# A change to a kernel

A Trainium2 kernel in raw Bass. Each change is traced through the code before it is run; then its result is given, and at the end why.

## The inputs

From the reference program:

~~~python
D_MODEL = 1024
BATCH = 1
SEQ = 1024
DEPTH = 1
DEC_BATCH = 1
DEC_SEQ = 64
PAST_LEN = 256
CHUNK = 64
D_MIX = D_MODEL
HEAD_DIM = 64
N_HEADS = (D_MIX // 2) // HEAD_DIM
N_KV_HEADS = 2
WINDOW = 128
N_PREV_CHUNKS = WINDOW // CHUNK
C_CONV = D_MIX - N_HEADS * HEAD_DIM
CONV_WIDTH = 31
N_GROUPS = 4
EXPERTS_PER_GROUP = 8
N_EXPERTS = N_GROUPS * EXPERTS_PER_GROUP
TOP_K = 2
D_EXPERT = D_MODEL // 2
PLE_DIM = 256
MOE_BLOCK = 128
EPS = 1e-6
Q_W = N_HEADS * HEAD_DIM
KV_W = N_KV_HEADS * HEAD_DIM
D_IN = Q_W + 2 * KV_W + 2 * C_CONV
IN_SPLITS = (Q_W, Q_W + KV_W, Q_W + 2 * KV_W, Q_W + 2 * KV_W + C_CONV)
kernel_name = 'hybrid_swa_conformer_hmoe_stream_step'
~~~

The reference program's inputs, by name, type and shape:

~~~text
x_prompt: float32 [1, 1024, 1024]
x_sample: float32 [1, 64, 1024]
p_prompt: float32 [1, 1, 1024, 256]
p_sample: float32 [1, 1, 64, 256]
cache_k: float32 [1, 1, 128, 2, 64]
cache_v: float32 [1, 1, 128, 2, 64]
state_conv: float32 [1, 1, 30, 512]
g_mix: float32 [1, 1024]
w_in: float32 [1, 1024, 1792]
g_q: float32 [1, 64]
g_k: float32 [1, 64]
sinks: float32 [1, 8]
w_dw: float32 [1, 31, 512]
b_dw: float32 [1, 512]
g_cn: float32 [1, 512]
b_cn: float32 [1, 512]
w_pw: float32 [1, 512, 512]
b_pw: float32 [1, 512]
g_oa: float32 [1, 512]
g_oc: float32 [1, 512]
w_out: float32 [1, 1024, 1024]
g_ffn: float32 [1, 1024]
w_coarse: float32 [1, 1024, 4]
b_coarse: float32 [1, 4]
w_fine: float32 [1, 4, 1024, 8]
b_fine: float32 [1, 4, 8]
w_e_gate: float32 [1, 32, 1024, 512]
w_e_up: float32 [1, 32, 1024, 512]
w_e_down: float32 [1, 32, 512, 1024]
g_ple: float32 [1, 1024]
w_ple_gate: float32 [1, 1024, 1024]
w_ple_proj: float32 [1, 256, 1024]
~~~

## The kernel

This version passes the check below. Parts that the changes do not touch are left out, as marked.

~~~python
from contextlib import ExitStack
import concourse.bass as bass
from concourse import mybir
ALU = mybir.AluOpType
ACT = mybir.ActivationFunctionType
AX = mybir.AxisListType
F32 = mybir.dt.float32
F32R = mybir.dt.float32r
BF16 = mybir.dt.bfloat16
I32 = mybir.dt.int32
P = 128
D = 1024
SEQ, SAMPLE = 1024, 64
TOKENS = SEQ + SAMPLE
NT = SEQ // P + 1
TS = NT - 1
KD = D // P
HD = 64
NH, NKV = 8, 2
QW, KVW = NH * HD, NKV * HD
C = 512
KC = C // P
TAPS = 31
# ... lines 24 to 26 left out
NG, EPG = 4, 8
NE = NG * EPG
# ... lines 29 to 37 left out
SPANS = ((0, 4), (4, 4), (8, 1))
UW = HALO + SEQ + HALO + SAMPLE
U_SAMPLE = HALO + SEQ
SPLIT_JOBS = 13
def rows_of(t):
    return P if t < TS else SAMPLE
def build_step(nc, a, o):
    ctx = ExitStack()
    with ctx:
        def sem(name):
            return ctx.enter_context(nc.semaphore(name))
        CONST, B_SIZE = 1524, 8576
        RAW_MOE = 6 * CH
# ... lines 51 to 54 left out
        ps = ctx.enter_context(nc.psum_tensor("ps", [P, 8, 512], F32))
        top = [0]
        def take(n):
            v = mem[:, top[0]:top[0] + n]
            top[0] += n
            return v
        def bank(b, n=512):
            return ps[:, b, 0:n]
# ... lines 63 to 66 left out
        lnh = take(KC * 2).rearrange("p (c j) -> p c j", c=KC)
# ... lines 68 to 79 left out
        neghalf = take(12)
        ssx, rsx = take(NT), take(NT)
# ... lines 82 to 88 left out
        ss1, r1 = take(1), take(1)
        assert top[0] <= CONST, top[0]
        top[0] = CONST
        R = take(NT * D).rearrange("p (t n) -> p t n", t=NT)
# ... lines 93 to 101 left out
        B0 = top[0] = A0 + RAW_MOE
        xb = [take(D) for _ in range(2)]
        gmix = take(D)
        gqk = take(QW + KVW)
        bias = take(NH * 2 * P).rearrange("p (h k) -> p h k", h=NH)
# ... lines 107 to 111 left out
        top[0] = B0 + 2 * D
        scr = take(2 * C)
        bpw, goc = take(C), take(C)
        gffn = take(D)
        hb = [take(D) for _ in range(2)]
        hT = take(D)
        junk3 = take(C // 2)
        assert top[0] <= B0 + B_SIZE
# ... lines 120 to 126 stand in the diff
        rev8, thr8 = take(8), take(8)
# ... lines 128 to 134 stand in the diff
        prod = take(NT * NE)
# ... lines 136 to 143 left out
        tmp48 = take(NBLK)
# ... lines 145 to 150 stand in the diff
        th = take(DE)
        y = take(D)
# ... lines 153 to 155 left out
        top[0] = A0
# ... lines 157 to 160 left out
        gple = xs[0]
# ... lines 162 to 177 left out
        s_wlv = sem("weights_lo_vector")
# ... lines 179 to 185 stand in the diff
        s_z = sem("projected")
# ... lines 187 to 192 left out
        s_conv = sem("conv_ops")
        s_zero = sem("conv_pad_zero")
        s_sq = sem("qk_squared")
        s_v = sem("v_copied")
        s_ssq = sem("qk_sums")
        s_r10 = sem("qk_rstd")
        s_zev = sem("qk_scaled")
# ... lines 200 to 215 left out
        s_ones = sem("ones_made")
        s_cs = sem("conv_sums")
# ... lines 218 to 220 left out
        s_cve = sem("conv_variance")
        s_crs = sem("conv_rstd")
        s_cdg = sem("conv_rstd_diagonal")
        s_cbc = sem("conv_rstd_spread")
        s_cn = sem("conv_scaled")
        s_cth = sem("conv_tanh")
        s_cy = sem("conv_half_normed")
        s_c2 = sem("conv_swished")
        s_ch = sem("swish_hi")
        s_cl = sem("swish_lo")
# ... lines 231 to 233 left out
        s_c3s = sem("pointwise_sum_squares")
        s_c3r = sem("pointwise_rstd")
# ... lines 236 to 238 left out
        s_hs = sem("h_sum_squares")
# ... lines 240 to 255 left out
        s_g = [sem("gathered_0"), sem("gathered_1")]
        s_idx = sem("slot_indices")
        s_idx0 = sem("first_indices")
        s_xst = sem("slots_transposed")
        s_xsh = sem("slots_hi")
        s_xsl = sem("slots_lo")
# ... lines 262 to 272 left out
        g_idx, g_gath, g_use = sem("ovf_indices"), sem("ovf_gathered"), sem("ovf_chunk_used")
# ... lines 274 to 277 left out
        s_gp = sem("ple_inputs_in")
# ... lines 279 to 310 left out
        J_QKV, J_PW, J_OUT = 4, 8, 9
# ... lines 312 to 328 left out
        def mixer_hi(eng, j):
            buffer, signal, count = chunk_buffer(j)
            eng.wait_ge(signal, 16 * count)
            region_free(eng, j)
            n, at = chunk_size(j), mixer_chunks[j][1]
            nc.scalar.activation(whl[:, 0, at:at + n].rearrange("p (a n) -> p a n", n=C), buffer, ACT.Copy).then_inc(s_whi, 1)
# ... lines 335 to 357 left out
        def extra_blocks(eng, count, block_of):
# ... lines 359 to 361 left out
            with eng.If(count > 2):
# ... lines 363 to 377 stand in the diff
                        src = uT[:, c, base + j:base + j + w].rearrange("p (t n) -> p t n", n=P)
                        acc = R[:, t0:t0 + nt, C + c * P:C + (c + 1) * P]
                        if j == 0:
                            if c == 0:
                                eng.wait_ge(s_uT, t0 + nt)
# ... lines 383 to 385 left out
                        else:
                            eng.wait_ge(s_conv, n - channels + 1)
# ... lines 388 to 391 left out
        def span_view(i, c):
            t0, nt = SPANS[i]
            return R[:, t0:t0 + nt, C + c * P:C + (c + 1) * P]
        def by_tile(v, i):
            nt = SPANS[i][1]
            return v[:, 0:nt * P].rearrange("p (t n) -> p t n", n=P)
# ... lines 398 to 401 left out
        def _(sp):
# ... lines 403 to 410 left out
            def load_chunk(j):
                buffer, signal, _ = chunk_buffer(j)
# ... lines 413 to 521 left out
            sp.dma_start(wproj.rearrange("p (k n) -> p k n", k=2), a["w_ple_proj"][0].rearrange("(k p) n -> p k n", p=P)).then_inc(s_gp, 16)
# ... lines 523 to 529 left out
                    sp.dma_start(gbuf[c % 3].rearrange("p (k n) -> p k n", k=4 if c < 4 else 2), expert_chunk(e, c)).then_inc(g_raw[c % 3], 16)
# ... lines 531 to 537 stand in the diff
                if t < NT:
                    r = rows_of(t)
                    if t >= 3:
# ... lines 541 to 546 stand in the diff
                    sp.dma_start(pin[t % 2][0:r], src).then_inc(s_p[t % 2], 16)
# ... lines 548 to 556 left out
        def _(pool):
            last_pow = []
            def rstd(dst, src, scale, signal, count):
                n = dst.shape[1]
                if last_pow:
                    pool.wait_ge(*last_pow)
                last_pow[:] = (signal, count)
                link(pool, "pool", nc.gpsimd.tensor_scalar(ms[:, 0:n], src, scale, EPS, ALU.mult, ALU.add))
                nc.gpsimd.tensor_tensor(dst, ms[:, 0:n], neghalf[:, 0:n], ALU.pow).then_inc(signal, 1)
# ... lines 566 to 570 left out
            nc.gpsimd.memset(R[:, TS, C:2 * C], 0.0).then_inc(s_zero, 1)
            nc.gpsimd.iota(bias[:, 0, :], [[-1, 2 * P]], base=P, channel_multiplier=1,
                           allow_small_or_imprecise_dtypes=True).then_inc(s_const, 1)
            def pool_chunk(j):
                mixer_lo(pool, nc.gpsimd, s_wlp, j, lo_cut(j), chunk_size(j))
            for t in range(NT):
                pool.wait_ge(s_ss, t + 1)
                rstd(rsx[:, t:t + 1], ssx[:, t:t + 1], 1.0 / D, s_rs, t + 1)
# ... lines 579 to 584 stand in the diff
            acc = R[:, TS, C:2 * C].rearrange("p (c n) -> p c n", c=KC)[:, :, 0:SAMPLE]
# ... lines 586 to 596 left out
            def channel_tap(j, half):
                t0 = SPANS[1][0] + 2 * half
                acc2 = R[:, t0:t0 + 2, C + (KC - 1) * P:C + KC * P]
                src = uT[:, KC - 1, t0 * P + j:(t0 + 2) * P + j].rearrange("p (t n) -> p t n", n=P)
# ... lines 601 to 614 left out
            for t in range(NT + 1):
                if t >= 1:
                    pool.wait_ge(s_osq, t)
                    pool.wait_ge(s_o, t - 1)
                    rstd(r1, ss1, 1.0 / C, s_ors, t)
# ... lines 620 to 637 stand in the diff
                pool.wait_ge(s_h, t)
                rstd(r1, ss1, 1.0 / D, s_hr, t + 1)
# ... lines 640 to 649 left out
            for c in range(4):
                pool.wait_ge(s_mhi, c + 1)
                for first, last, signal in ((0, LOV, s_mlv), (LOV, CH, s_mlp)):
# ... lines 653 to 661 stand in the diff
                pool.sem_inc(s_go, 1)
            def gather(b, signal):
                nc.gpsimd.indirect_dma_start(out=xs[b], out_offset=None, in_=H,
                                             in_offset=bass.IndirectOffsetOnAxis(ap=idxg_cur[b].bitcast(I32), axis=0),
                                             bounds_check=TOKENS - 1, oob_is_err=False).then_inc(signal, 16)
# ... lines 667 to 674 left out
            for e in range(2):
                link(pool, "pool", nc.gpsimd.tensor_copy(idxg_cur[e].bitcast(I32), col(idx_gather, e).bitcast(I32)))
# ... lines 677 to 685 stand in the diff
                for b in range(2):
                    e = e0 + b
                    pool.wait_ge(s_xst, e + 1)
                    pool.wait_ge(s_g[b], 8 * e0 + 16)
# ... lines 690 to 702 left out
            pool.wait_ge(s_g[0], 16 * (NE // 2 + 1))
            pool.wait_ge(s_g[1], 16 * (NE // 2 + 1))
            pool.wait_ge(s_sc_d, 16 * (NE + 1))
            pool.wait_ge(s_xst, NE + 1)
            def ovf_block(j):
                nc.gpsimd.tensor_copy(idxg_cur[0].bitcast(I32), col(idx_gather, j + NE).bitcast(I32)).then_inc(g_idx, 1)
# ... lines 709 to 717 stand in the diff
                pool.wait_ge(g_scat, 16 * j + 16)
                passed()
# ... lines 720 to 726 left out
        def _(act):
            def square_sum(src, junk, out, signal):
                nc.scalar.activation(junk, src, ACT.Square, accum_out=out).then_inc(signal, 1)
            def junk_of(v, n):
                return v.bitcast(BF16)[:, 0:n]
# ... lines 732 to 743 left out
            nc.scalar.activation(uT[:, :, U_SAMPLE:U_SAMPLE + HALO], ps[:, 7, 0:KC * HALO].rearrange("p (c n) -> p c n", c=KC),
                                 ACT.Copy).then_inc(s_stt, 1)
            nc.scalar.activation(kcache[0:HD, :], ps[0:HD, 7, KC * HALO:KC * HALO + NKV * P], ACT.Copy).then_inc(s_stt, 1)
            nc.scalar.activation(convw.rearrange("p c j -> p (c j)"), ps[:, 7, TAPS_AT:TAPS_AT + KC * CROWS], ACT.Copy).then_inc(s_stt, 1)
            nc.scalar.activation(lnh, ps[:, 7, TAPS_AT:TAPS_AT + KC * CROWS].rearrange("p (c j) -> p c j", c=KC)[:, :, TAPS + 1:CROWS],
                                 ACT.Copy, scale=0.5).then_inc(s_stt, 1)
# ... lines 750 to 752 left out
            mixer_hi(act, 2)
            mixer_hi(act, 3)
# ... lines 755 to 760 stand in the diff
                if t == NT - 1:
# ... lines 762 to 769 left out
                nc.scalar.activation(pT[:, 0:C], bank(zb + 1), ACT.Tanh, scale=0.5).then_inc(s_th, 1)
# ... lines 771 to 801 left out
            for t in range(NT + 1):
# ... lines 803 to 806 left out
                if t < NT:
                    act.wait_ge(s_qkt, t + 1)
                    nc.scalar.activation(qT[0:HD, :], banks2(4)[0:HD, :], ACT.Copy).then_inc(s_qT, 1)
                    src = ps[0:HD, 6, 0:NKV * P].rearrange("p (g k) -> p g k", g=NKV)
# ... lines 811 to 822 left out
                if t >= 1:
                    act.wait_ge(s_oe, t)
                    act.wait_ge(s_ors, t - 1)
                    square_sum(R[:, t - 1, 0:QW], junk_of(u2, QW), ss1, s_osq)
                if t + 1 < NT:
# ... lines 828 to 835 stand in the diff
            for i in range(3):
                for c in range(KC):
                    act.wait_ge(s_c1, KC * i + c + 1)
                    n = SPANS[i][1] * P
                    nc.scalar.activation(by_tile(c_sq[i][:, c * n:(c + 1) * n], i), span_view(i, c), ACT.Square).then_inc(s_cq, 1)
            for i in range(3):
                for c in range(KC):
                    n = SPANS[i][1] * P
# ... lines 844 to 852 stand in the diff
                    b, at = swish_at(i, c)
                    act.wait_ge(s_c2, KC * i + c + 1)
# ... lines 855 to 860 stand in the diff
                        act.wait_ge(s_c3s, t)
                    square_sum(R[:, t, C:2 * C], junk_of(junk3, C), ssx[:, t:t + 1], s_c3s)
            mixer_hi(act, SPLIT_JOBS - 1)
            for h in range(2):
                x_hi(2 * NT, h, h)
            for t in range(NT + 2):
# ... lines 867 to 869 left out
                if t >= 2:
                    if t >= 3:
                        act.wait_ge(s_rl, t - 2)
                    for h in range(2):
                        act.wait_ge(s_ht, 2 * (t - 2) + h + 1)
                        nc.scalar.activation(hT[:, (1 - h) * C:(2 - h) * C], bank(7 - h), ACT.Copy).then_inc(s_hT, 1)
                if t < NT:
# ... lines 877 to 883 stand in the diff
            nc.scalar.activation(e2, mt, ACT.Exp).then_inc(s_rta, 1)
            def expert_hi(J, slot, c, arrived, used):
# ... lines 886 to 888 left out
                nc.scalar.activation(whl[:, 0, slot * CH:(slot + 1) * CH], raw[c], ACT.Copy).then_inc(s_mhi, 1)
            def slots_hi(b, count):
                act.wait_ge(s_xst, count)
                nc.scalar.activation(ahl[:, b, 0, :], banks2(0), ACT.Copy).then_inc(s_xsh, 1)
# ... lines 893 to 898 left out
            with act.Fori(0, NE, 2) as e0:
                for b in range(2):
# ... lines 901 to 905 left out
                    nc.scalar.activation(th, bank(2), ACT.Tanh, scale=0.5).then_inc(s_mth, 1)
# ... lines 907 to 909 left out
                    nc.scalar.activation(hhl[:, 0, :], bank(4), ACT.Copy).then_inc(s_hh, 1)
# ... lines 911 to 915 left out
# ... lines 916 to 921 stand in the diff
                nc.scalar.activation(th, bank(2), ACT.Tanh, scale=0.5).then_inc(g_act, 1)
                act.wait_ge(g_pe, 2 * j + 2)
                nc.scalar.activation(xs[0][:, 0:DE], bank(4), ACT.Copy).then_inc(g_act, 1)
# ... lines 925 to 927 left out
            def x2_square(t):
# ... lines 929 to 931 left out
                square_sum(R[:, t, :], junk_of(th, D), ssx[:, t:t + 1], s_3s)
            def x2_hi(t):
# ... lines 934 to 941 stand in the diff
            for t in range(NT):
                if t >= 1:
# ... lines 944 to 946 left out
                    nc.scalar.activation(tg[(t - 1) % 2], banks2(2), ACT.Tanh, scale=0.5).then_inc(s_3th, 1)
# ... lines 948 to 955 left out
        def _(dve):
# ... lines 957 to 960 left out
            def convs(n):
                for _ in range(n):
                    if done[0] < CONV_OPS:
                        next(conv)
                        done[0] += 1
            def dve_chunk(j):
                mixer_lo(dve, nc.vector, s_wlv, j, 0, lo_cut(j))
            def x_norm(n):
                dve.wait_ge(s_x[n % 2], 16 * (n // 2 + 1))
                if n < NT:
                    dve.wait_ge(s_rs, n + 1)
                if n == 0:
                    dve.wait_ge(s_gm, 16)
                t = n % NT
                nc.vector.scalar_tensor_tensor(xb[n % 2], xb[n % 2], rsx[:, t:t + 1], gmix, ALU.mult, ALU.mult).then_inc(s_xn, 1)
            def x_lo(n, half, b):
                dve.wait_ge(s_xh, 2 * n + half + 1)
                at = slice(half * C, (half + 1) * C)
                lo_part(nc.vector, ahl[:, n % 2, 1, at], ahl[:, n % 2, 0, at], bank(b)).then_inc(s_xl, 1)
            def ev(t):
# ... lines 981 to 984 left out
# ... lines 985 to 990 stand in the diff
            for h in range(NH - 1, -1, -1):
                chain(nc.vector.tensor_scalar(bias[:, h, :], bias[:, 0, :], 2.0 ** (-8.0 * (h + 1) / NH), None, ALU.mult))
            chain(nc.vector.memset(bias[0:64, :, 192:256], NEG))
# ... lines 994 to 1001 left out
            for t in range(NT):
# ... lines 1003 to 1006 left out
                else:
                    x_lo(n, 0, 0)
# ... lines 1009 to 1018 stand in the diff
                nc.vector.tensor_reduce(ss10, qkn[:, 0:QW + KVW].rearrange("p (h d) -> p h d", d=HD), AX.X, ALU.add).then_inc(s_ssq, 1)
            def qk_norm(t):
                dve.wait_ge(s_r10, t + 1)
                dve.wait_ge(s_v, t + 1)
                dve.wait_ge(s_ssq, t + 1)
                nc.vector.tensor_tensor(qkn[:, 0:QW + KVW].rearrange("p (h d) -> p h d", d=HD),
                                        banks2(2)[:, 0:QW + KVW].rearrange("p (h d) -> p h d", d=HD),
                                        r10.unsqueeze(2).broadcast_to([P, NH + NKV, HD]), ALU.mult).then_inc(s_zev, 1)
                dve.wait_ge(s_zev, t + 1)
# ... lines 1028 to 1052 left out
            def attention_norm(t):
                dve.wait_ge(s_ors, t + 1)
                dve.wait_ge(s_oe, t + 1)
                nc.vector.scalar_tensor_tensor(R[:, t, 0:QW], R[:, t, 0:QW], r1, goa, ALU.mult, ALU.mult).then_inc(s_o, 1)
            dve.wait_ge(s_ld, 16 * LOADS)
# ... lines 1058 to 1063 stand in the diff
                if t + 2 < NT:
                    x_norm(NT + t + 2)
                convs(7)
# ... lines 1067 to 1075 left out
                if t < NT:
# ... lines 1077 to 1093 stand in the diff
                dve.wait_ge(s_crs, i + 1)
# ... lines 1095 to 1123 stand in the diff
                        nc.vector.tensor_tensor(R[:, t, C:2 * C], bank(4 + t % 2), bpw, ALU.add).then_inc(s_c3, 1)
                    if t > t0:
                        dve.wait_ge(s_c3r, t)
# ... lines 1127 to 1333 left out
        def _(pe):
            def transposes(n, half, src, b, free=None):
                for i in range(4):
# ... lines 1337 to 1344 stand in the diff
            pe.wait_ge(s_st, 16 * 6)
            for c in range(KC):
                nc.tensor.transpose(ps[:, 7, c * HALO:(c + 1) * HALO], S[0:HALO, c * P:(c + 1) * P], ident[0:HALO, 0:HALO])
                nc.tensor.transpose(ps[:, 7, TAPS_AT + c * CROWS:TAPS_AT + (c + 1) * CROWS], u2[0:CROWS, c * P:(c + 1) * P],
                                    ident[0:CROWS, 0:CROWS])
            for g in range(NKV):
# ... lines 1351 to 1364 stand in the diff
                for k in range(KD):
                    if t == 0 and k % 2 == 0:
                        weights_ready(pe, k // 2)
                    if k % 4 == 0:
                        pe.wait_ge(s_xl, 2 * t + k // 4 + 1)
# ... lines 1370 to 1421 left out
            def attend(t, hf):
# ... lines 1423 to 1429 left out
                for i in range(4):
                    h = 4 * hf + i
                    for s in range(1 if t == 0 else 0, 2):
                        slot = t % 3 if s else before
                        last = nc.tensor.matmul(bank(1)[:, h * HD:(h + 1) * HD], pT[:, (2 * i + s) * P:(2 * i + s + 1) * P],
# ... lines 1435 to 1445 stand in the diff
                        pe.wait_ge(s_pT, 2 * t - 1)
# ... lines 1447 to 1449 left out
                    for g in range(NKV):
# ... lines 1451 to 1458 stand in the diff
                    score(t, 0)
# ... lines 1460 to 1463 left out
                if t < NT:
                    prob_transpose(t, 0)
# ... lines 1466 to 1491 stand in the diff
                pe.wait_ge(s_cl, KC * (i + 1))
                for t in range(t0, t0 + nt):
                    if t >= 2:
                        pe.wait_ge(s_c3, t - 1)
                    for c in range(KC):
                        b, at = swish_at(i, c)
                        at = slice(at.start + (t - t0) * P, at.start + (t - t0 + 1) * P)
                        last = split_product(bank(4 + t % 2), ahl[:, b, 0, at], ahl[:, b, 1, at], slice(PW0 + c * C, PW0 + (c + 1) * C),
# ... lines 1500 to 1505 stand in the diff
                pe.wait_ge(s_c4, 1)
                transposes(0, h, R[:, 0, :], h).then_inc(s_xt, 1)
            for t in range(NT + 2):
                n = 2 * NT + t + 1
                if t + 1 < NT:
                    pe.wait_ge(s_c4, t + 2)
                    for h in range(2):
                        pe.wait_ge(s_xl, 2 * n - 1 + h)
                        transposes(0, h, R[:, t + 1, :], h).then_inc(s_xt, 1)
# ... lines 1515 to 1521 left out
                if t < NT:
# ... lines 1523 to 1525 left out
                    for k in range(KD):
                        if t == 0 and k % 2 == 0:
                            weights_ready(pe, J_OUT + k // 2)
                        if k % 4 == 0:
                            pe.wait_ge(s_xl, 2 * (n - 1) + k // 4 + 1)
# ... lines 1531 to 1534 left out
                if t >= 2:
                    pe.wait_ge(s_hT, 2 * q + 2)
# ... lines 1537 to 1542 stand in the diff
            nc.tensor.matmul(bank(0, NE), tri, A12[:, 0:NE], start=True, stop=True)
            nc.tensor.matmul(ps[:, 0, NE:(NT + 1) * NE], tri, A12[:, NE:(NT + 1) * NE], start=True, stop=False)
# ... lines 1545 to 1570 left out
            with pe.Fori(0, NE, 2) as e0:
                for b in range(2):
# ... lines 1573 to 1590 left out
                    for c in (4, 5):
                        blocks = []
                        for i in range(4):
                            k = 2 * (c - 4) + i // 2
                            at = slice(k * P, (k + 1) * P)
# ... lines 1596 to 1602 stand in the diff
                for c in range(4):
# ... lines 1604 to 1634 left out
            def ple_project(t):
                pe.wait_ge(s_3pT, t + 1)
                pe.wait_ge(s_3m, t)
                for k in range(PLE // P):
                    for i in range(2):
                        last = nc.tensor.matmul(bank(4 + i), pT3[t % 2][:, k * P:(k + 1) * P], wproj[:, k * D + i * C:k * D + (i + 1) * C],
                                                start=(k == 0), stop=(k == PLE // P - 1))
                last.then_inc(s_3p, 1)
# ... lines 1643 to 1648 stand in the diff
                    x2_transpose(t + 1)
                    p_transpose(t + 1)
                pe.wait_ge(s_3th, t)
                for k in range(KD):
# ... lines 1653 to 1657 left out
                    hi, lo = act_tile(t % 2, k)
# ... lines 1659 to 1665 stand in the diff
_OUTS = [('y_prompt', (1, SEQ, D)), ('y_sample', (1, SAMPLE, D)),
# ... lines 1667 to 1684 left out
~~~

## The check

Each version is built for the chip and then run in the instruction-level simulator with its race detector on. The run must end, and the outputs must be finite and agree with the reference within bounds. A version can fail by a data race, a semaphore race, a deadlock, NaN or inf, wrong values, a read of memory that it has not written, or a refusal by the build. The simulator fills memory that was never written with NaN and refuses most reads of bytes that still belong to an earlier tile.

## Change 1, to the kernel above

~~~diff
--- before.py
+++ after.py
@@ -120,7 +120,8 @@
         hb2 = mem[:, B0 + 2 * D + 4 * C + D:B0 + 2 * D + 4 * C + D + 4 * C]
         c_sq = [hb2, raw[4], hT[:, 0:C]]
         c_th = [raw[5], hb2, hT[:, 0:C]]
-        c_rs = [scr[:, 0:C], scr[:, C:2 * C], hT[:, C:C + P]]
+        c_rs = [scr[:, P:P + C], hT[:, C:2 * C], scr[:, P + C:2 * P + C]]
+        c_ones = scr[:, 0:P]
         ones = kcache[:, 0:P]
         top[0] = B0
         iota = take(P)
@@ -128,7 +129,7 @@
         tri = take(P)
         dc, eqc, og = take(NT * NG), take(NT * NG), take(NT * NG)
         gmx, se, m1, m2, mt, e2, rw = (take(NT) for _ in range(7))
-        lsel, eqf, o1, o2 = (take(NT * EPG) for _ in range(4))
+        eqf, o1, o2 = (take(NT * EPG) for _ in range(3))
         A1, A2 = take(NT * NE), take(NT * NE)
         A12 = take((NT + 1) * NE)
         pos = take((NT + 1) * NE)
@@ -145,6 +146,8 @@
         eb = take(NOVF * NE)
         idmask = take(NT)
         tab = take(2 * NBLK)
+        lsel = take(NT * EPG)
+        assert top[0] - NT * EPG >= B0 + 2 * D
         assert top[0] <= B0 + B_SIZE, top[0] - B0
         top[0] = B0
         xs = [take(D) for _ in range(2)]
@@ -179,7 +182,9 @@
         s_wlp = sem("weights_lo_pool")
         s_ss = sem("sum_squares_x")
         s_rs = sem("rstd_x")
+        s_xs = sem("x_scaled")
         s_xn = sem("x_normed")
+        s_xnp = sem("x_normed_by_pool")
         s_xt = sem("x_transposed")
         s_xh = sem("x_hi")
         s_xl = sem("x_lo")
@@ -363,15 +368,18 @@
                 with eng.Fori(2, NOVF) as j:
                     with eng.If(count > j):
                         block_of(j)
+        def first_extra(j):
+            return isinstance(j, int) and j == 0
         gbuf = [graw, raw[4], raw[5]]
         LOADS = NH + NKV + 2 + 1 + NG + 2
-        SPAN_CHANNELS = (KC, KC - 1)
-        CONV_OPS = sum(SPAN_CHANNELS) * TAPS
+        CONV_PARTS = ((0, 2, KC), (2, 2, KC), (4, 4, KC - 1))
+        CONV_OPS = sum(channels for _, _, channels in CONV_PARTS) * TAPS
+        CONV_FIRST = 2 * KC * TAPS
         POOL_STEPS = 3 * TAPS
         TAPS_AT = KC * HALO + NKV * P
         def conv_ops(eng):
             n = 0
-            for (t0, nt), channels in zip(SPANS, SPAN_CHANNELS):
+            for t0, nt, channels in CONV_PARTS:
                 w, base = nt * P, t0 * P
                 for j in range(TAPS):
                     for c in range(channels):
@@ -531,7 +539,6 @@
             n_ovf = sp.value_load(novf[0:1, 0:1].bitcast(I32), min_val=0, max_val=NOVF)
             extra_blocks(sp, n_ovf, ovf_block)
             sp.wait_ge(s_moe, 1)
-            sp.dma_start(gple, a["g_ple"][0].partition_broadcast(P)).then_inc(s_gp, 16)
             sp.wait_ge(s_mlv, 6 * NE + 4)
             sp.wait_ge(s_mlp, 6 * NE + 4)
             for t in range(NT + 3):
@@ -541,6 +548,8 @@
                         sp.wait_ge(s_x2, t - 2)
                     for k in range(2):
                         sp.dma_start(yb[t % 3][k][0:r], Y[k * TOKENS + t * P:k * TOKENS + t * P + r]).then_inc(s_y[t % 3], 16)
+                    if t == 0:
+                        sp.dma_start(gple, a["g_ple"][0].partition_broadcast(P)).then_inc(s_gp, 16)
                     if t >= 2:
                         sp.wait_ge(s_3pt, t - 1)
                     src = a["p_prompt"][0, 0, t * P:(t + 1) * P] if t < TS else a["p_sample"][0, 0]
@@ -579,6 +588,9 @@
                 if t == 0:
                     for j in range(4):
                         pool_chunk(j)
+                if t >= 2:
+                    pool.wait_ge(s_xs, t - 1)
+                    nc.gpsimd.tensor_tensor(xb[t % 2], xb[t % 2], gmix, ALU.mult).then_inc(s_xnp, 1)
             for j in range(4, 9):
                 pool_chunk(j)
             POOL_PER_TILE = 11
@@ -620,18 +632,21 @@
                 if t + 1 < NT:
                     pool.wait_ge(s_ssq, t + 2)
                     rstd(r10, ss10, 1.0 / HD, s_r10, t + 2)
+                if t == NT - 1:
+                    pool.wait_ge(s_xn, NT + 2)
+                    nc.gpsimd.memset(c_ones, 1.0).then_inc(s_ones, 1)
                 conv_steps(POOL_PER_TILE * t, POOL_PER_TILE * (t + 1))
             pool.sem_inc(s_convs, 1)
-            for j in range(J_OUT, SPLIT_JOBS - 1):
-                pool_chunk(j)
+            for i, (t0, nt) in enumerate(SPANS):
+                pool.wait_ge(s_cve, i + 1)
+                nc.gpsimd.tensor_tensor(rsx[:, t0:t0 + nt], ssx[:, t0:t0 + nt], neghalf[:, 0:nt], ALU.pow).then_inc(s_crs, 1)
             pool.wait_ge(s_oe, NT)
             nc.gpsimd.memset(ones, 1.0).then_inc(s_ones, 1)
             for i, (t0, nt) in enumerate(SPANS):
-                pool.wait_ge(s_cve, i + 1)
-                nc.gpsimd.tensor_tensor(rsx[:, t0:t0 + nt], ssx[:, t0:t0 + nt], neghalf[:, 0:nt], ALU.pow).then_inc(s_crs, 1)
-            for t in range(NT):
-                pool.wait_ge(s_c3s, t + 1)
-                rstd(rsx[:, t:t + 1], ssx[:, t:t + 1], 1.0 / C, s_c3r, t + 1)
+                pool_chunk(J_OUT + i)
+                for t in range(t0, t0 + nt):
+                    pool.wait_ge(s_c3s, t + 1)
+                    rstd(rsx[:, t:t + 1], ssx[:, t:t + 1], 1.0 / C, s_c3r, t + 1)
             pool_chunk(SPLIT_JOBS - 1)
             for t in range(NT):
                 pool.wait_ge(s_hs, t + 1)
@@ -653,9 +668,6 @@
                     lo_part(nc.gpsimd, whl[:, 1, c * CH + first:c * CH + last], whl[:, 0, c * CH + first:c * CH + last],
                             raw[c][:, first:last]).then_inc(signal, 1)
             pool.wait_ge(s_tab, 1)
-            for b in range(2):
-                nc.gpsimd.memset(xs[b], 0.0).then_inc(s_idx0, 1)
-            pool.wait_ge(s_idx0, 2)
             def col(table, v):
                 return table[:, v:v + 1] if isinstance(v, int) else table[:, bass.ds(v, 1)]
             def passed():
@@ -677,9 +689,9 @@
                 gather(e, s_g[e])
             nc.gpsimd.memset(y, 0.0).then_inc(s_idx0, 1)
             nc.gpsimd.memset(w_cur[0], 4096.0).then_inc(s_idx0, 1)
-            pool.wait_ge(s_idx0, 4)
+            pool.wait_ge(s_idx0, 2)
             nc.gpsimd.tensor_copy(idxs_cur[0].bitcast(I32), w_cur[0]).then_inc(s_idx0, 1)
-            pool.wait_ge(s_idx0, 5)
+            pool.wait_ge(s_idx0, 3)
             scatter(0, s_sc_d)
             pool.wait_ge(s_sc_d, 16)
             with pool.Fori(0, NE, 2) as e0:
@@ -709,9 +721,10 @@
                 nc.gpsimd.tensor_copy(idxs_cur[0].bitcast(I32), col(idx_scatter, j + NE).bitcast(I32)).then_inc(g_idx, 1)
                 nc.gpsimd.tensor_copy(w_cur[0], col(wtab, j + NE)).then_inc(g_idx, 1)
                 pool.wait_ge(g_idx, 3 * j + 3)
-                passed()
-                gather(0, g_gath)
-                pool.wait_ge(g_gath, 16 * j + 16)
+                if not first_extra(j):
+                    passed()
+                    gather(0, g_gath)
+                    pool.wait_ge(g_gath, 16 * j)
                 pool.wait_ge(g_dve, 3 * j + 3)
                 passed()
                 scatter(0, g_scat)
@@ -755,6 +768,9 @@
             for t in range(NT):
                 if t + 2 < NT:
                     x_square(t + 2)
+                    act.wait_ge(s_rs, t + 3)
+                    act.wait_ge(s_ss, t + 3)
+                    nc.scalar.activation(xb[t % 2], xb[t % 2], ACT.Copy, scale=rsx[:, t + 2:t + 3]).then_inc(s_xs, 1)
                 if t + 1 < NT:
                     x_hi(t + 1, 0, 0)
                     x_hi(t + 1, 1, 1)
@@ -828,8 +844,6 @@
                     square_qk(t + 1)
                 if t < NT:
                     pt_copy(t, 0)
-            for j in range(J_OUT, SPLIT_JOBS - 1):
-                mixer_hi(act, j)
             act.wait_ge(s_kv, 16 * 6)
             act.wait_ge(s_convs, 1)
             act.wait_ge(s_oe, NT)
@@ -844,9 +858,6 @@
                     act.wait_ge(s_cn, KC * i + c + 1)
                     nc.scalar.activation(by_tile(c_th[i][:, c * n:(c + 1) * n], i), span_view(i, c), ACT.Tanh,
                                          bias=lnh[:, c, 1:2], scale=lnh[:, c, 0:1]).then_inc(s_cth, 1)
-                    act.wait_ge(s_cth, KC * i + c + 1)
-                    nc.scalar.activation(span_view(i, c), span_view(i, c), ACT.Identity,
-                                         bias=lnh[:, c, 1:2], scale=lnh[:, c, 0:1]).then_inc(s_cy, 1)
             for i, (t0, nt) in enumerate(SPANS):
                 for c in range(KC):
                     n = nt * P
@@ -855,6 +866,7 @@
                     if i >= 1:
                         act.wait_ge(s_pw, t0)
                     nc.scalar.activation(ahl[:, b, 0, at], c_th[i][:, c * n:(c + 1) * n], ACT.Copy).then_inc(s_ch, 1)
+                mixer_hi(act, J_OUT + i)
                 for t in range(t0, t0 + nt):
                     act.wait_ge(s_c3, t + 1)
                     if t >= 1:
@@ -877,7 +889,7 @@
                     act.wait_ge(s_x1, t + 1)
                     if t >= 1:
                         act.wait_ge(s_hr, t)
-                    square_sum(R[:, t, :], junk_of(scr, D), ss1, s_hs)
+                    square_sum(R[:, t, :], junk_of(scr[:, P:2 * C], D), ss1, s_hs)
             act.wait_ge(s_rta, 1)
             nc.scalar.activation(eqc, dc, ACT.Exp).then_inc(s_rta, 1)
             act.wait_ge(s_rta, 3)
@@ -916,6 +928,8 @@
                     nc.scalar.activation(y[:, 0:C], bank(5), ACT.Copy, scale=w_cur[b]).then_inc(s_y0, 1)
             act.wait_ge(s_tab, 1)
             def ovf_block(j):
+                if first_extra(j):
+                    act.wait_ge(s_g[1], 16 * (NE // 2 + 1))
                 act.wait_ge(g_pe, 2 * j + 1)
                 nc.scalar.activation(xs[1], banks2(0), ACT.Copy).then_inc(g_act, 1)
                 act.wait_ge(g_use, 6 * j + 5)
@@ -934,8 +948,12 @@
                 for h in range(2):
                     act.wait_ge(s_3t, 2 * t + h + 1)
                     nc.scalar.activation(ahl[:, t % 2, 0, h * C:(h + 1) * C], bank(h), ACT.Copy).then_inc(s_3h, 1)
+                if t >= 1:
+                    p_turned(t)
+            def p_turned(t):
                 act.wait_ge(s_3pt, t + 1)
                 nc.scalar.activation(pT3[t % 2], bank(6, PLE), ACT.Copy).then_inc(s_3pT, 1)
+            p_turned(0)
             for t in range(3):
                 x2_square(t)
             x2_hi(0)
@@ -985,6 +1003,7 @@
                 if t == TS:
                     dve.wait_ge(s_uout, 1)
                 nc.vector.scalar_tensor_tensor(u2, pT[:, 0:C], 1.0, bank(zb), ALU.add, ALU.mult).then_inc(s_u, 1)
+            CONVS_BY_TILE = (0, 0, 27, 27, 27, 27, 27, 27, 27)
             x_norm(0)
             dve.wait_ge(s_const, 1)
             chain(nc.vector.scalar_tensor_tensor(bias[:, 0, :], bias[:, 0, :], -1.0, bias[:, 0, :], ALU.mult, ALU.min))
@@ -1009,10 +1028,11 @@
                     x_lo(n, 1, 0)
                     for j in range(J_QKV, J_OUT - 1):
                         dve_chunk(j)
-                x_norm(t + 2)
+                if t + 2 >= NT:
+                    x_norm(t + 2)
                 ev(t)
-                if t >= 4:
-                    convs(18)
+                if t >= 2:
+                    convs(CONVS_BY_TILE[t])
             dve_chunk(J_OUT - 1)
             def qk_sums(t):
                 dve.wait_ge(s_sq, t + 1)
@@ -1058,6 +1078,8 @@
             qk_sums(0)
             qk_norm(0)
             for t in range(NT + 1):
+                if t == NT:
+                    convs(CONV_OPS)
                 if t + 1 < NT:
                     x_lo(NT + t + 1, 0, 0)
                     x_lo(NT + t + 1, 1, 0)
@@ -1077,17 +1099,15 @@
                     biased(t, 1)
                 if t + 1 < NT:
                     qk_norm(t + 1)
-            convs(CONV_OPS)
-            for j in range(J_OUT, SPLIT_JOBS - 1):
-                dve_chunk(j)
             dve.wait_ge(s_ld2, 16 * 3)
-            for i in range(3):
+            def centre(i):
                 dve.wait_ge(s_cs, i + 1)
                 for c in range(KC):
-                    nc.vector.scalar_tensor_tensor(span_view(i, c), by_tile(bank(i), i), -1.0 / C, span_view(i, c),
+                    nc.vector.scalar_tensor_tensor(span_view(i, c), by_tile(bank((0, 2, 3)[i]), i), -1.0 / C, span_view(i, c),
                                                    ALU.mult, ALU.add).then_inc(s_c1, 1)
             for i in range(3):
-                t0, nt = SPANS[i]
+                centre(i)
+            for i, (t0, nt) in enumerate(SPANS):
                 dve.wait_ge(s_cvv, i + 1)
                 nc.vector.tensor_scalar(ssx[:, t0:t0 + nt], ps[:, 5 - i, t0:t0 + nt], 1.0 / C, EPS, ALU.mult, ALU.add).then_inc(s_cve, 1)
             for i, (t0, nt) in enumerate(SPANS):
@@ -1095,29 +1115,41 @@
                 for t in range(t0, t0 + nt):
                     nc.vector.tensor_scalar(c_rs[i][:, (t - t0) * P:(t - t0 + 1) * P], ident, rsx[:, t:t + 1], None,
                                             ALU.mult).then_inc(s_cdg, 1)
-            for i in range(3):
+            def scale_rows(i):
                 dve.wait_ge(s_cbc, i + 1)
                 dve.wait_ge(s_cq, KC * (i + 1))
                 dve.wait_ge(s_c1, KC * (i + 1))
                 for c in range(KC):
-                    nc.vector.tensor_tensor(span_view(i, c), span_view(i, c), by_tile(bank((6, 7, 0)[i]), i), ALU.mult).then_inc(s_cn, 1)
+                    nc.vector.tensor_tensor(span_view(i, c), span_view(i, c), by_tile(bank((6, 7, 1)[i]), i), ALU.mult).then_inc(s_cn, 1)
             def swish(i):
                 n = SPANS[i][1] * P
+                for c in range(KC):
+                    dve.wait_ge(s_cth, KC * i + c + 1)
+                    dve.wait_ge(s_cn, KC * i + c + 1)
+                    nc.vector.tensor_scalar(span_view(i, c), span_view(i, c), lnh[:, c, 0:1], lnh[:, c, 1:2], ALU.mult, ALU.add).then_inc(s_cy, 1)
                 for c in range(KC):
                     dve.wait_ge(s_cy, KC * i + c + 1)
                     th_c = by_tile(c_th[i][:, c * n:(c + 1) * n], i)
                     nc.vector.scalar_tensor_tensor(th_c, th_c, 1.0, span_view(i, c), ALU.add, ALU.mult).then_inc(s_c2, 1)
-            swish(0)
-            for i, (t0, nt) in enumerate(SPANS):
-                n = nt * P
+            def swish_lo(i):
+                n = SPANS[i][1] * P
                 for c in range(KC):
                     b, at = swish_at(i, c)
                     dve.wait_ge(s_ch, KC * i + c + 1)
                     lo_part(nc.vector, ahl[:, b, 1, at], ahl[:, b, 0, at], c_th[i][:, c * n:(c + 1) * n]).then_inc(s_cl, 1)
-                if i == 0:
+            scale_rows(0)
+            scale_rows(1)
+            swish(0)
+            scale_rows(2)
+            swish_lo(0)
+            for i, (t0, nt) in enumerate(SPANS):
+                if i >= 1:
+                    swish_lo(i)
+                else:
                     swish(1)
                     swish(2)
                     dve.wait_ge(s_c2, 3 * KC)
+                dve_chunk(J_OUT + i)
                 for t in range(t0, t0 + nt + 1):
                     if t < t0 + nt:
                         dve.wait_ge(s_pw, t + 1)
@@ -1337,8 +1369,10 @@
                     k = 4 * half + i
                     last = nc.tensor.transpose(ps[:, b, i * P:(i + 1) * P], src[:, k * P:(k + 1) * P], ident)
                 return last
-            def x_transpose(n, half, b, src, ready):
-                pe.wait_ge(*ready)
+            def x_normed(n):
+                return (s_xnp, n - 1) if 2 <= n < NT else (s_xn, n + 1 if n < 2 else n + 1 - (NT - 2))
+            def x_transpose(n, half, b, src):
+                pe.wait_ge(*x_normed(n))
                 pe.wait_ge(s_xl, 2 * n + half if n >= NT else max(0, 2 * n + half - 1))
                 transposes(n, half, src, b).then_inc(s_xt, 1)
             pe.wait_ge(s_id, 1)
@@ -1351,14 +1385,14 @@
                 last = nc.tensor.transpose(ps[0:HD, 7, KC * HALO + g * P:KC * HALO + (g + 1) * P], S[:, C + g * HD:C + (g + 1) * HD], ident)
             last.then_inc(s_stt, 1)
             for h in range(2):
-                x_transpose(0, h, h, xb[0], (s_xn, 1))
+                x_transpose(0, h, h, xb[0])
             for t in range(NT):
                 if t + 1 < NT:
                     for h in range(2):
-                        x_transpose(t + 1, h, h, xb[(t + 1) % 2], (s_xn, t + 2))
+                        x_transpose(t + 1, h, h, xb[(t + 1) % 2])
                 else:
                     for h in range(2):
-                        x_transpose(NT, h, 0, xb[NT % 2], (s_xn, NT + 1))
+                        x_transpose(NT, h, 0, xb[NT % 2])
                 zb = 2 + 2 * (t % 2)
                 if t >= 2:
                     pe.wait_ge(s_u, t - 1)
@@ -1435,11 +1469,21 @@
                                                 vb[:, slot, hf * HD:(hf + 1) * HD],
                                                 start=(s == 0 or t == 0), stop=(s == 1))
                 last.then_inc(s_pv, 1)
+            def channel_sums(i):
+                pe.wait_ge(s_ones, 1)
+                if i == 0:
+                    pe.wait_ge(s_conv, CONV_FIRST)
+                    pe.wait_ge(s_xl, 4 * NT)
+                    pe.wait_ge(s_zev, NT)
+                    pe.wait_ge(s_v, NT)
+                for c in range(KC):
+                    last = nc.tensor.matmul(bank((0, 2, 3)[i], SPANS[i][1] * P), c_ones, span_view(i, c), start=(c == 0), stop=(c == KC - 1))
+                last.then_inc(s_cs, 1)
             qkv(0, 0)
             qkv(0, 1)
             for t in range(NT + 1):
                 if t + 1 < NT:
-                    x_transpose(NT + t + 1, 0, 0, xb[(NT + t + 1) % 2], (s_xn, NT + t + 2))
+                    x_transpose(NT + t + 1, 0, 0, xb[(NT + t + 1) % 2])
                 if t < NT:
                     pe.wait_ge(s_qkn, t + 1)
                     if t >= 1:
@@ -1451,8 +1495,10 @@
                         last = nc.tensor.transpose(ps[0:HD, 6, g * P:(g + 1) * P], qkn[:, QW + g * HD:QW + (g + 1) * HD], ident)
                     last.then_inc(s_qkt, 1)
                 if t + 1 < NT:
-                    x_transpose(NT + t + 1, 1, 0, xb[(NT + t + 1) % 2], (s_xn, NT + t + 2))
+                    x_transpose(NT + t + 1, 1, 0, xb[(NT + t + 1) % 2])
                     qkv(t + 1, 0)
+                if t == NT:
+                    channel_sums(0)
                 if t >= 1:
                     prob_transpose(t - 1, 1)
                 if t < NT:
@@ -1466,26 +1512,23 @@
                     score(t, 1)
                     attend(t, 0)
             pe.wait_ge(s_oe, NT)
-            pe.wait_ge(s_ones, 1)
             pe.wait_ge(s_conv, CONV_OPS)
             pe.wait_ge(s_convs, 1)
-            for i in range(3):
-                for c in range(KC):
-                    last = nc.tensor.matmul(bank(i, SPANS[i][1] * P), ones, span_view(i, c), start=(c == 0), stop=(c == KC - 1))
-                last.then_inc(s_cs, 1)
+            channel_sums(1)
+            channel_sums(2)
             for i in range(3):
                 t0, nt = SPANS[i]
                 n = nt * P
                 pe.wait_ge(s_cq, KC * (i + 1))
                 for t in range(nt):
                     for c in range(KC):
-                        last = nc.tensor.matmul(ps[:, 5 - i, t0 + t:t0 + t + 1], c_sq[i][:, c * n + t * P:c * n + (t + 1) * P], ones[:, 0:1],
+                        last = nc.tensor.matmul(ps[:, 5 - i, t0 + t:t0 + t + 1], c_sq[i][:, c * n + t * P:c * n + (t + 1) * P], c_ones[:, 0:1],
                                                 start=(c == 0), stop=(c == KC - 1))
                 last.then_inc(s_cvv, 1)
             for i, (t0, nt) in enumerate(SPANS):
                 pe.wait_ge(s_cdg, t0 + nt)
                 pe.wait_ge(s_c1, KC * (i + 1))
-                nc.tensor.matmul(bank((6, 7, 0)[i], nt * P), ones, c_rs[i][:, 0:nt * P], start=True, stop=True).then_inc(s_cbc, 1)
+                nc.tensor.matmul(bank((6, 7, 1)[i], nt * P), c_ones, c_rs[i][:, 0:nt * P], start=True, stop=True).then_inc(s_cbc, 1)
             weights_ready(pe, J_PW)
             pe.wait_ge(s_cve, 3)
             for i, (t0, nt) in enumerate(SPANS):
@@ -1500,6 +1543,7 @@
                                              c == 0, c == KC - 1)
                     last.then_inc(s_pw, 1)
             pe.wait_ge(s_c1, 3 * KC)
+            pe.wait_ge(s_cn, 3 * KC)
             pe.wait_ge(s_c3, NT)
             pe.wait_ge(s_o, NT)
             for h in range(2):
@@ -1537,6 +1581,7 @@
                     for k in range(KD):
                         last = nc.tensor.matmul(bank(6, NR), hT[:, k * P:(k + 1) * P], wr[:, k, :], start=(k == 0), stop=(k == KD - 1))
                     last.then_inc(s_rl, 1)
+            pe.wait_ge(s_ones, 2)
             pe.wait_ge(s_ld, 16 * LOADS)
             pe.wait_ge(s_rt, 1)
             pe.wait_ge(s_const, 6)
@@ -1596,7 +1641,10 @@
                             blocks.append((5 + i % 2, hhl[:, 0, at], hhl[:, 1, at], k == 0, k == KE - 1))
                         expert_product(6 * e + c, slot(c), blocks).then_inc(s_use, 1)
             def ovf_block(j):
-                pe.wait_ge(g_gath, 16 * j + 16)
+                if first_extra(j):
+                    pe.wait_ge(s_xsl, NE + 1)
+                else:
+                    pe.wait_ge(g_gath, 16 * j)
                 transposes(0, 0, xs[0], 0)
                 transposes(0, 1, xs[0], 1).then_inc(g_pe, 1)
                 pe.wait_ge(g_act, 3 * j + 1)
@@ -1643,6 +1691,7 @@
             pe.wait_ge(s_moe, 1)
             pe.wait_ge(s_gp, 16 * 2)
             p_transpose(0)
+            ple_project(0)
             x2_transpose(0)
             for t in range(NT):
                 if t + 1 < NT:
@@ -1659,7 +1708,8 @@
                     for i in range(2):
                         last = split_product(bank(2 + i), hi, lo, slice(k * D + i * C, k * D + (i + 1) * C), k == 0, k == KD - 1)
                 last.then_inc(s_3g, 1)
-                ple_project(t)
+                if t >= 1:
+                    ple_project(t)
 _INS = ['x_prompt', 'x_sample', 'p_prompt', 'p_sample', 'cache_k', 'cache_v', 'state_conv', 'g_mix', 'w_in', 'g_q', 'g_k',
         'sinks', 'w_dw', 'b_dw', 'g_cn', 'b_cn', 'w_pw', 'b_pw', 'g_oa', 'g_oc', 'w_out', 'g_ffn', 'w_coarse', 'b_coarse',
         'w_fine', 'b_fine', 'w_e_gate', 'w_e_up', 'w_e_down', 'g_ple', 'w_ple_gate', 'w_ple_proj']
~~~

### Trace

1. The diff, in order.
 - `c_rs` moves to scr[128:640], hT[512:1024] and scr[640:768]; `c_ones` = scr[0:128]. `lsel` (72 words) moves behind `tab`.
 - Semaphores `s_xs` and `s_xnp` are new. `first_extra` is new, and `CONV_PARTS` gives (4+4+3)*31 = 341 ops, with CONV_FIRST 248.
 - SP: the `gple` load moves behind the first `yb` loads.
 - Pool: a gmix product for tiles 2..8, the `c_ones` memset, the rstd power moved up, chunks 9..11 one per span, the xs memsets gone, the first overflow gather gone.
 - ACT: scaling of xb, chunks 9..11 moved, Identity removed, scr[P:] as junk, a wait on `s_g[1]`, `p_turned`.
 - DVE: conv counts, `centre`, `scale_rows`, half-norm on DVE, `swish_lo`.
 - PE: `x_normed`, `channel_sums` in banks 0, 2, 3, spread into banks 6, 7, 1, new waits, `ple_project(0)` early.

2. Counts of `s_xn`: DVE norms n = 0, 1 and then n = 9..17. `x_normed(9)` wants 9+1-7 = 3 and `x_normed(17)` wants 11. The total is 2+9 = 11, which is also `pool.wait_ge(s_xn, NT + 2)`. For n = 2, `s_xnp` wants 1; for n = 8, 7, and Pool raises it for t = 2..8. The counts agree.

3. Tile 2: ACT at t=0 runs `x_square(2)`, waits `s_rs` 3 and `s_ss` 3, scales xb[0] and raises `s_xs` to 1; Pool at t=2 waits 1 and multiplies by gmix. Pool must first have run chunks 0..3, whose hi parts ACT issues before the loop. Last trip: ACT t=6 scales tile 8 in xb[0], and Pool t=8 wants `s_xs` 7. No cycle. Does Pool read `gmix` before it landed? DVE waits `s_gm` in `x_norm(0)`. PE's transpose follows it, and tile 2 can only be loaded over xb[0] once that transpose has read it, so the chain reaches `s_xs`, given SP's load wait in the omitted lines.

4. `rsx[:, 2]` is read by DVE at n=11 without an own wait on `s_rs` 3. DVE's `x_lo(2, ...)` waits on `s_xh` from ACT, which had waited `s_rs` 3. Ordered.

5. Convolution: part 0 needs `s_uT` 2 and starts at t=2; the old first part needed 4 at t=4, the same lag. 27 ops at t=2..8 give 189; 14 in each of nine attention trips give 315; the rest, 26, run at t=9. Op 124 (tiles 2, 3) is met at t=6 and wants `s_uT` 4; op 248 wants 8 in the attention phase. `n - channels + 1` still names the previous tap of the same channel within each part.

6. `channel_sums(0)` at PE t=9 waits `s_conv` 248, `s_xl` 36, `s_zev` 9, `s_v` 9 and `s_ones` 1. `x_lo(17, 1)` is half 36. DVE reaches op 252 at its t=4. Pool's memset at t=8 follows `s_osq` 8, which needs tile 7's output, already issued by PE. Can PE's wait block the producers? DVE's remaining 26 ops need only uT and its own counts. No cycle.

7. `c_ones` lies on gmix bytes 0..127 (in words): the eleventh `s_xn` is the last DVE read of gmix, and Pool's own reads are covered by the waits in its later `rstd` calls. ACT's later junk is `scr[:, P:2*C]`: 896 words against 512 needed, so c_ones is spared.

8. PSUM banks. Bank 0 is freed by `s_xl` 36 and banks 2, 3 by `s_zev` and `s_v`. Variance for i=2 goes to `5 - i` = bank 3, where `channel_sums(2)` also wrote. Collision? Its matmuls wait `s_cq` 12, and each ACT square waits `s_c1`, so `centre(2)` has read bank 3. Bank 1, written by the third spread, follows `pe.wait_ge(s_oe, NT)`; its reuse by the next transposes has the new `s_cn` 12 wait. The Trainium skill's collision rule, one engine at a time per bank and quadrant, is met at these places.

9. `c_rs[1]` fills hT[512:1024], that is B0+7680 to B0+8192, next to `c_sq[2]` = hT[0:512] without overlap. The bytes' attention-time owner is omitted, but DVE's write follows `s_crs`, `s_cve`, `s_cvv`, `s_cq` and ACT's `s_oe` NT wait.

10. Swish order. DVE: rows 0, rows 1, swish 0, rows 2, lo 0. ACT does all twelve tanh before the first `s_ch`. Tanh 8..11 need `s_cn` 12, raised before DVE stops on `s_ch`. The in-place DVE half-norm waits for `s_cth`, the tanh that reads the same bytes, and takes lnh columns 0 (scale) and 1 (bias) as Identity did, both fp32 [P, 1]. This closes.

11. Chunks 9, 10, 11: ACT `mixer_hi(9)` precedes its `s_c3` waits, DVE `dve_chunk(9)` precedes its first `s_c3`, Pool chunk 9 precedes `s_c3s`. The count order of `s_whi` stays 9, 10, 11, 12. Could SP be held by a later chunk load while DVE waits `s_ld2`? SP's order and `chunk_buffer` are omitted, so this stays a risk that the printed lines do not establish. Later use of `ones` by routing has `s_ones` 2.

12. xs without memset: out-of-bounds rows keep old bytes. The words B0..B0+2047 were xb, fully loaded with x, and then routing tables, so nothing is unwritten. Such rows carry stale values; the padding scatter is dropped out of bounds, and a row of slots affects only its own output row if finite. `lsel` moved out, with an assert that it lies beyond 2D. The other tables there include masks, exponentials and counts, as far as names show. `s_idx0` counts drop 4 to 2 and 5 to 3, matching the two memsets and the copy.

13. First overflow block: xs[0] already holds block NE from the loop's prefetch, `s_g[0]` 272 = 17 gathers. PE waits `s_xsl` 33 so banks 0, 1 are read out. ACT's overwrite of xs[1] waits `s_g[1]` 272. For j=1 Pool raises the first `g_gath`, 16, and PE wants 16*1. Register j starts at 2, so `first_extra` is false there. Does y or `w_cur` lose an order that `g_gath` gave? Pool's `g_idx` increments follow its `s_sc_d` wait, so a consumer waiting on `g_idx` is safe; the lines that write y here are omitted.

14. PLE: PE `ple_project(0)` wants `s_3pT` 1; ACT's `p_turned(0)` comes before `x2_square` and wants `s_3pt` 1. `x2_hi` turns only t>=1, and the loop projects only t>=1: nine each. SP issues `gple` with no added wait at t=0, and PE's `s_gp` 32 is met.

15. Every traced count and hand-over closes. The riskiest new access is the first overflow block's work on xs[1] and y, closed for xs[1] by `act.wait_ge(s_g[1], 16 * (NE // 2 + 1))`; for y it leans on omitted lines, as does SP's chunk order. A pass is forecast, with a race in the overflow block as the leading alternative.

Verdict before the run: it passes the check (chance of passing: 70 in 100).

### Result

The version passed the check.

## Why change 1 passed

A near version failed with a semaphore race:

~~~text
SemaphoreRace: Pool (I-517) increments semaphore 121:x_normed from 2 to 3 and is not ordered after PE (I-4584)'s wait for it >= 2, which can be met by DVE (I-2516) (incremented it to 2) and also by this update: on hardware the wait may pass after either.
~~~

From that version to this one (the hunks that bear on the fault; 9 others are left out):

~~~diff
--- before.py
+++ after.py
@@ -185,4 +185,5 @@
         s_xs = sem("x_scaled")
         s_xn = sem("x_normed")
+        s_xnp = sem("x_normed_by_pool")
         s_xt = sem("x_transposed")
         s_xh = sem("x_hi")
@@ -587,5 +591,5 @@
                 if t >= 2:
                     pool.wait_ge(s_xs, t - 1)
-                    nc.gpsimd.tensor_tensor(xb[t % 2], xb[t % 2], gmix, ALU.mult).then_inc(s_xn, 1)
+                    nc.gpsimd.tensor_tensor(xb[t % 2], xb[t % 2], gmix, ALU.mult).then_inc(s_xnp, 1)
             for j in range(4, 9):
                 pool_chunk(j)
@@ -630,5 +634,5 @@
                     rstd(r10, ss10, 1.0 / HD, s_r10, t + 2)
                 if t == NT - 1:
-                    pool.wait_ge(s_xn, 2 * NT)
+                    pool.wait_ge(s_xn, NT + 2)
                     nc.gpsimd.memset(c_ones, 1.0).then_inc(s_ones, 1)
                 conv_steps(POOL_PER_TILE * t, POOL_PER_TILE * (t + 1))
@@ -1359,6 +1370,8 @@
                     last = nc.tensor.transpose(ps[:, b, i * P:(i + 1) * P], src[:, k * P:(k + 1) * P], ident)
                 return last
-            def x_transpose(n, half, b, src, ready):
-                pe.wait_ge(*ready)
+            def x_normed(n):
+                return (s_xnp, n - 1) if 2 <= n < NT else (s_xn, n + 1 if n < 2 else n + 1 - (NT - 2))
+            def x_transpose(n, half, b, src):
+                pe.wait_ge(*x_normed(n))
                 pe.wait_ge(s_xl, 2 * n + half if n >= NT else max(0, 2 * n + half - 1))
                 transposes(n, half, src, b).then_inc(s_xt, 1)
@@ -1373,12 +1386,12 @@
             last.then_inc(s_stt, 1)
             for h in range(2):
-                x_transpose(0, h, h, xb[0], (s_xn, 1))
+                x_transpose(0, h, h, xb[0])
             for t in range(NT):
                 if t + 1 < NT:
                     for h in range(2):
-                        x_transpose(t + 1, h, h, xb[(t + 1) % 2], (s_xn, t + 2))
+                        x_transpose(t + 1, h, h, xb[(t + 1) % 2])
                 else:
                     for h in range(2):
-                        x_transpose(NT, h, 0, xb[NT % 2], (s_xn, NT + 1))
+                        x_transpose(NT, h, 0, xb[NT % 2])
                 zb = 2 + 2 * (t % 2)
                 if t >= 2:
@@ -1471,5 +1484,5 @@
             for t in range(NT + 1):
                 if t + 1 < NT:
-                    x_transpose(NT + t + 1, 0, 0, xb[(NT + t + 1) % 2], (s_xn, NT + t + 2))
+                    x_transpose(NT + t + 1, 0, 0, xb[(NT + t + 1) % 2])
                 if t < NT:
                     pe.wait_ge(s_qkn, t + 1)
@@ -1483,5 +1496,5 @@
                     last.then_inc(s_qkt, 1)
                 if t + 1 < NT:
-                    x_transpose(NT + t + 1, 1, 0, xb[(NT + t + 1) % 2], (s_xn, NT + t + 2))
+                    x_transpose(NT + t + 1, 1, 0, xb[(NT + t + 1) % 2])
                     qkv(t + 1, 0)
                 if t == NT:
~~~

The near version broke at the handover of normed tiles to PE. DVE norms n = 0, 1 and 9 to 17, while Pool finishes tiles 2 to 8.

In the near version both engines raised `s_xn`, and PE waited with `(s_xn, t + 2)`. The message says Pool's increment from 2 to 3 is not ordered after PE's wait for 2. It adds that this wait can be met by DVE's increment or by Pool's. That wait is the one for tile 1: of the removed PE waits on `s_xn`, only `t + 2` at t = 0 gives 2. Pool's product for tile 2 waits on `s_xs`; no printed line puts it after PE's wait for tile 1 or after DVE's norm of tile 1. A count of 2 therefore need not mean that tile 1 is normed.

Here Pool ends with `.then_inc(s_xnp, 1)`, and `x_normed` sends PE to `(s_xnp, n - 1)` for `2 <= n < NT`, otherwise to `s_xn`. Each semaphore has one incrementing engine, in that engine's tile order. The counts agree: `s_xn` reaches 2 + 9 = 11, so `pool.wait_ge(s_xn, NT + 2)` waits for DVE's last norm before `c_ones` overwrites the old `gmix` words. `s_xnp` reaches 7.

The rule comes from the message: unordered increments of two engines must not both be able to meet one wait. That the split removes the report follows from the code and the pass. No chip run of either version is shown.

The trace in hindsight. Step 2 decided it: its counts of 11 and 7 are right, but it never says why the semaphores had to be separate, namely that unordered increments of two engines must not both be able to meet one wait. Step 15 puts the riskiest access in the first overflow block; the near version's reported fault was in the norm handover. Its "Every traced count and hand-over closes" says more than the trace showed: step 11 left SP's chunk order open, and step 13 left the writer of `y` to omitted lines.

Steps 3, 9, 11, 12 and 13 rest partly on left-out lines; step 12 also guesses from table names that stale rows are finite. The pass settles these doubts for the simulator's run only: no deadlock from chunk order, no unwritten read through `xs`, and no reported race.

To carry over. When a change moves some of a stage's work to a second engine, check whether both engines raise the semaphore that a consumer counts; if an increment that a wait does not count is ordered neither after that wait nor after the increments it counts, matching totals are not enough.
